# A change to a kernel

A Trainium2 kernel in raw Bass. Each change is traced through the code before it is run; then its result is given, and at the end why.

## The inputs

From the reference program:

~~~python
D_MODEL = 1024
BATCH = 1
SEQ = 256
DEPTH = 2
D_PLE = 256
HEAD_DIM = 64
FOX_WIDTH = D_MODEL // 2
FOX_HEADS = FOX_WIDTH // HEAD_DIM
HGRN_WIDTH = D_MODEL // 2
HGRN_HEADS = HGRN_WIDTH // HEAD_DIM
HGRN_KEY_DIM = HEAD_DIM
HGRN_VAL_DIM = HEAD_DIM
D_MIX = FOX_WIDTH + HGRN_WIDTH
IN_SPLIT_SIZES = (FOX_WIDTH, FOX_WIDTH, FOX_WIDTH, FOX_HEADS, HGRN_WIDTH, HGRN_WIDTH, HGRN_WIDTH, HGRN_WIDTH)
D_IN = sum(IN_SPLIT_SIZES)
IN_SPLIT_IDX = tuple(int(v) for v in np.cumsum(IN_SPLIT_SIZES)[:-1])
Q_BLOCK = 128
CHUNK = 64
D_FF = 2816
N_EXPERTS = 8
TOP_K = 2
D_EXPERT = 3584
N_DENSE = (DEPTH + 1) // 2
N_MOE = DEPTH // 2
EPS = 1e-6
kernel_name = "hybrid_fox_hgrn2_moe_ple_trunk"
_drawn_inputs = setup_inputs
def setup_inputs(seed: int = 0) -> dict:
    key = jax.random.key(seed)
    ks = jax.random.split(key, 21)
    def nrm(k, shape, scale):
        return jax.random.normal(k, shape, jnp.float32) * scale
    def gain(k, shape):
        return 1.0 + nrm(k, shape, 0.02)
    return {
        'x': nrm(ks[0], (BATCH, SEQ, D_MODEL), 1.0),
        'p': nrm(ks[1], (DEPTH, BATCH, SEQ, D_PLE), 1.0),
        'w_in': nrm(ks[2], (DEPTH, D_MODEL, D_IN), D_MODEL ** -0.5),
        'fox_gate_bias': 2.0 + nrm(ks[3], (DEPTH, FOX_HEADS), 0.5),
        'fox_out_gain': gain(ks[4], (DEPTH, FOX_WIDTH)),
        'hgrn_lb_logits': nrm(ks[5], (DEPTH, HGRN_WIDTH), 0.1),
        'hgrn_out_gain': gain(ks[6], (DEPTH, HGRN_WIDTH)),
        'w_out': nrm(ks[7], (DEPTH, D_MIX, D_MODEL), D_MIX ** -0.5),
        'mix_norm_gain': gain(ks[8], (DEPTH, D_MODEL)),
        'ffn_norm_gain': gain(ks[9], (DEPTH, D_MODEL)),
        'ple_norm_gain': gain(ks[10], (DEPTH, D_MODEL)),
        'w_ffn_gate': nrm(ks[11], (N_DENSE, D_MODEL, D_FF), D_MODEL ** -0.5),
        'w_ffn_up': nrm(ks[12], (N_DENSE, D_MODEL, D_FF), D_MODEL ** -0.5),
        'w_ffn_down': nrm(ks[13], (N_DENSE, D_FF, D_MODEL), D_FF ** -0.5),
        'w_router': nrm(ks[14], (N_MOE, D_MODEL, N_EXPERTS), D_MODEL ** -0.5),
        'w_exp_gate': nrm(ks[15], (N_MOE, N_EXPERTS, D_MODEL, D_EXPERT), D_MODEL ** -0.5),
        'w_exp_up': nrm(ks[16], (N_MOE, N_EXPERTS, D_MODEL, D_EXPERT), D_MODEL ** -0.5),
        'w_exp_down': nrm(ks[17], (N_MOE, N_EXPERTS, D_EXPERT, D_MODEL), D_EXPERT ** -0.5),
        'w_ple': nrm(ks[18], (DEPTH, D_PLE, D_MODEL), D_PLE ** -0.5),
        'w_ple_gate': nrm(ks[19], (DEPTH, D_MODEL, D_MODEL), D_MODEL ** -0.5),
        'final_norm_gain': gain(ks[20], (D_MODEL,)),
    }
def setup_inputs(seed=0):
    import zlib
    import numpy as np
    out = dict(_drawn_inputs(seed))
    spreads = {}
    factors = {'hgrn_out_gain': 4.846,
     'ple_norm_gain': 40.115,
     'final_norm_gain': 25.621,
     'ffn_norm_gain': 2.877,
     'fox_out_gain': 2.723}
    for name, (base, spread) in spreads.items():
        noise = np.random.default_rng([zlib.crc32(name.encode()), seed]).standard_normal(out[name].shape)
        drawn = base * np.exp(spread * noise) if base else spread * noise
        out[name] = __import__('jax').numpy.asarray(drawn.astype(out[name].dtype))
    for name, factor in factors.items():
        out[name] = (out[name] * factor).astype(out[name].dtype)
    return out
~~~

## The kernel

This version passes the check below. Parts that the changes do not touch are left out, as marked.

~~~python
from contextlib import ExitStack
import concourse.bass as bass
from concourse import mybir
P = 128
DEPTH = 2
SEQ = 256
TT = SEQ // P
D = 1024
KT = D // P
DPLE = 256
PKT = DPLE // P
HD = 64
# ... lines 13 to 20 left out
HALF = KT // 2
CHUNK = HALF * NC
# ... lines 23 to 31 left out
LEVELS = [1, 2, 4, 8, 16, 32, 64]
# ... lines 33 to 41 left out
COL = dict(fq=0, fk=W, fv=2 * W, fg=3 * W, hq=3 * W + NH, hf=4 * W + NH, hi=5 * W + NH, hg=6 * W + NH)
IN_ORDER = ["hg", "hf", "hq", "fq", "fk", "hi", "fv"]
# ... lines 44 to 77 left out
STATIC = static_chunks()
# ... lines 79 to 83 left out
def split_before(turn):
    return 4 * turn - (4 if turn > TURN_NORM[MOE_NORM] else 0)
# ... lines 86 to 91 left out
def trunk(nc, x, p, w_in, fox_gate_bias, fox_out_gain, hgrn_lb_logits, hgrn_out_gain, w_out,
# ... lines 93 to 95 left out
    with ctx:
# ... lines 97 to 108 left out
        uTh = sb("uTh", [P, KT, SEQ], F32R)
        uTl = sb("uTl", [P, KT, SEQ], F32R)
# ... lines 111 to 121 left out
        before = sb("before", [P, P])
        ones = sb("ones", [P, SEQ])
# ... lines 124 to 183 left out
        uTeh, uTel = uTh[:, :, 0:P], uTl[:, :, 0:P]
# ... lines 185 to 188 left out
        def bank(b, *shape):
            if len(shape) == 2:
                return psum[b][:, 0:shape[0] * shape[1]].rearrange("p (a b) -> p a b", a=shape[0])
            return psum[b][:, :]
# ... lines 193 to 219 left out
        hi_a = sem("hi_a")
# ... lines 221 to 228 left out
        small_in = sem("small_in")
# ... lines 230 to 233 left out
        consts = sem("consts")
# ... lines 235 to 237 left out
        zeroed = sem("zeroed")
        vec_T = sem("vec_T")
        vec_ready = sem("vec_ready")
        dchain = sem("dchain")
# ... lines 242 to 248 left out
        uh_ready = sem("uh_ready")
        uT_ready = sem("uT_ready")
# ... lines 251 to 257 left out
        tile0_in = sems("tile0_in", DEPTH)
# ... lines 259 to 284 left out
        def source(key):
# ... lines 286 to 288 left out
            if kind == "in":
                return rows_of(w_in[l], hf * HALF, HALF, COL[c], NC)
            if kind == "out":
                return rows_of(w_out[l], hf * HALF, HALF, c * NC, NC)
            if kind in ("fg", "fu"):
# ... lines 294 to 296 left out
                return rows_of(w, hf * HALF, HALF, c * NC, NC)
# ... lines 298 to 301 left out
            return rows_of(w_ple_gate[l], hf * HALF, HALF, c * NC, NC)
# ... lines 303 to 310 left out
        def _(sp):
            for t in range(TT):
                sp.dma_start(h[:, t, :], x[0, t * P:(t + 1) * P, :]).then_inc(x_in[t], 16)
            for n, key in enumerate(STATIC):
                src = source(key)
                if n == RAW:
# ... lines 317 to 319 left out
                    with nc.allow_non_contiguous_dma(reason="a few gate biases, one per partition"):
                        for c0 in (0, HD):
                            sp.dma_start(bias[c0:c0 + NH, :], fox_gate_bias.rearrange("l h -> h l")).then_inc(small_in, 16)
                    sp.dma_start(wr[:, :, :], w_router[0].rearrange("(k p) e -> p k e", p=P)).then_inc(small_in, 16)
# ... lines 324 to 326 left out
            def expert(i, e):
                for n, (kind, r, hf) in enumerate(EXP_ORDER):
# ... lines 329 to 332 left out
                    else:
                        w = w_exp_gate if kind == "g" else w_exp_up
                        src = w[0, bass.ds(e, 1), hf * HALF * P:(hf + 1) * HALF * P, r * NC:(r + 1) * NC]
                    s = (NSTATIC + n) % RAW
                    sp.dma_start(as_k(raw[:, s, :], 2 if kind == "d" else HALF),
# ... lines 338 to 357 left out
        def _(pool):
# ... lines 359 to 366 left out
            for t in (masks, before, pick):
                v = t[:, :, :] if len(t.shape) == 3 else t[:, :]
                nc.gpsimd.memset(v, 0.0).then_inc(zeroed, 1)
            nc.gpsimd.memset(causal[:, :], 0.0).then_inc(zeroed, 1)
            nc.gpsimd.memset(ones[:, :], 1.0).then_inc(zeroed, 1)
            nc.gpsimd.memset(scores[:, :, :, :], 0.0).then_inc(zeroed, 1)
            nc.gpsimd.iota(iota[:, :], pattern=[[1, P]], base=0, channel_multiplier=0,
                           allow_small_or_imprecise_dtypes=True).then_inc(consts, 1)
# ... lines 375 to 379 left out
            pool.wait_ge(zeroed, ZEROED)
            nc.gpsimd.affine_select(out=causal[:, :], in_=causal[:, :], compare_op=ALU.is_ge, fill=NEG,
                                    base=0, pattern=[[-1, P]], channel_multiplier=1).then_inc(consts, 1)
            nc.gpsimd.affine_select(out=before[:, :], in_=before[:, :], compare_op=ALU.is_ge, fill=1.0,
                                    base=0, pattern=[[-1, P]], channel_multiplier=1).then_inc(consts, 1)
            nc.gpsimd.affine_select(out=pick[:, :, :], in_=pick[:, :, :], compare_op=ALU.not_equal, fill=1.0,
                                    base=0, pattern=[[-1, NH], [0, P]], channel_multiplier=1).then_inc(consts, 1)
            pool.wait_ge(consts, 4)
            nc.gpsimd.affine_select(out=pick[:, :, :], in_=pick[:, :, :], compare_op=ALU.not_equal, fill=1.0,
                                    base=-HD, pattern=[[-1, NH], [0, P]], channel_multiplier=1).then_inc(consts, 1)
            nc.gpsimd.affine_select(out=masks[:, NL - 1, :], in_=masks[:, NL - 1, :], compare_op=ALU.not_equal,
                                    fill=1.0, base=0, pattern=[[-1, P]], channel_multiplier=1).then_inc(consts, 1)
            built = 6
            for i, m in enumerate(LEVELS):
                nb = P // (2 * m)
                v = masks[:, i, :].rearrange("p (b u m) -> p b u m", u=2, m=m)[:, :, 1, :]
                nc.gpsimd.affine_select(out=v, in_=v, compare_op=ALU.is_ge, fill=1.0, base=-m,
                                        pattern=[[-2 * m, nb], [0, m]], channel_multiplier=1).then_inc(consts, 1)
                built += 1
                pool.wait_ge(consts, built)
                nc.gpsimd.affine_select(out=v, in_=v, compare_op=ALU.is_ge, fill=0.0, base=0,
                                        pattern=[[-2 * m, nb], [0, m]], channel_multiplier=1).then_inc(consts, 1)
                built += 1
            assert built == CONSTS
# ... lines 404 to 425 left out
        def _(act):
# ... lines 427 to 444 left out
            def hi_upto(m):
                while ahead[0] <= min(m, NSTATIC - 1):
                    n = ahead[0]
                    act.wait_ge(filled[n % RAW], 16 * fills(n))
                    if n >= SPLIT:
                        act.wait_ge(consumed, n - SPLIT + 1)
                    nc.scalar.activation(whi[:, n % SPLIT, :], raw[:, n % RAW, :], ACT.Copy).then_inc(hi_a, 1)
                    ahead[0] += 1
            def hi_parts(turn, t):
                for q in range(2):
                    act.wait_ge(tmp_ready, 4 * turn + 2 * t + q + 1)
                    s = slice(t * P, (t + 1) * P)
                    nc.scalar.activation(uTh[:, 4 * q:4 * q + 4, s], uT[:, 4 * q:4 * q + 4, s], ACT.Copy).then_inc(uh_ready, 1)
# ... lines 458 to 473 left out
            def head_root(l, j):
                c = slice(j * NH, (j + 1) * NH)
                act.wait_ge(hms[l], j + 1)
                nc.scalar.activation(hy[:, c], hm[:, c], ACT.Ln).then_inc(hln[l], 1)
                act.wait_ge(hln[l], j + 1)
                nc.scalar.activation(hy[:, c], hy[:, c], ACT.Exp, scale=-0.5).then_inc(hry[l], 1)
            def head_hi(l, j):
                half, t = 1 - j // 2, j % 2
                act.wait_ge(tmp_ready, 4 * TURN_MIX[l] + j + 1)
                s = (slice(None), slice(4 * half, 4 * half + 4), slice(t * P, (t + 1) * P))
                nc.scalar.activation(uTh[s], uT[s], ACT.Copy).then_inc(uh_ready, 1)
            def mixer(l):
                first = STATIC.index(("in", l, "hg", 0))
# ... lines 487 to 490 left out
                hi_upto(first + 3)
                out_of(hgate[:, 0, :], bank(0), ACT.Silu, 1.0, tile0_in[l], 1)
                out_of(hgate[:, 1, :], bank(1), ACT.Silu, 1.0, consumed, first + 2)
                nc.scalar.preload_act_table(ACT.Sigmoid)
                hi_upto(first + 4)
                for c in range(2):
                    b = bank((3 + c) % 4, 2, SEQ)
                    act.wait_ge(consumed, first + 3 + c)
                    nc.scalar.activation(fT[:, 2 * c:2 * c + 2, :], b, ACT.Sigmoid)
                    nc.scalar.activation(keyT[:, 2 * c:2 * c + 2, :], b, ACT.Sigmoid, scale=-1.0).then_inc(proj_a[l], 1)
                    hi_upto(first + 5 + c)
# ... lines 502 to 509 left out
                hi_upto(first + 8)
                for j, (to, scale) in enumerate(((hqT, 1.0), (qT, HD ** -0.5), (kT, 1.0))):
                    for c in range(2):
                        u = 5 + 2 * j + c
                        out_of(to[:, 2 * c:2 * c + 2, :], bank(u % 4, 2, SEQ), ACT.Copy, scale, consumed, first + u)
                        hi_upto(first + u + (4 if j == 0 and c == 0 else 5))
                for par in range(2):
                    act.wait_ge(lev[l], 2 * (STEPS - 1) + par + 1)
                    nc.scalar.activation(cross[:, par::2, :], bank(step_bank(STEPS - 1) + par, NP, P), ACT.Copy).then_inc(cross_ready[l], 1)
                hi_upto(first + 16)
                out_of(hv[:, 0, :], bank(3), ACT.Copy, 1.0, tile0_in[l], 2)
                unit_exp(l, 0)
                unit_exp(l, 1)
                out_of(hv[:, 1, :], bank(0), ACT.Copy, 1.0, consumed, first + 12)
                hi_upto(first + 17)
                pT_out(l, 0)
                pT_out(l, 1)
                unit_exp(l, 2)
                unit_exp(l, 3)
                head_square(l, 0, HGRN_BANK[0], hgrn_o[l], 1)
                head_root(l, 0)
                head_square(l, 1, HGRN_BANK[1], hgrn_o[l], 2)
                out_of(fv[:, 0, :], bank(1), ACT.Copy, 1.0, tile0_in[l], 3)
                pT_out(l, 2)
                pT_out(l, 3)
                head_root(l, 1)
                unit_exp(l, 4)
                unit_exp(l, 5)
                head_hi(l, 0)
                out_of(fv[:, 1, :], bank(2), ACT.Copy, 1.0, consumed, first + 14)
                pT_out(l, 4)
                pT_out(l, 5)
                head_hi(l, 1)
                head_square(l, 2, FOX_BANK[0], fox_o[l], 1)
# ... lines 544 to 552 stand in the diff
                nc.scalar.activation(pT[0][:, :, :], bank(P_BANK[l], PKT, SEQ), ACT.Copy).then_inc(pT_hi[l], 1)
            def gate(l, t, n, *ready):
                act.wait_ge(*ready)
                nc.scalar.activation(sig[:, t, n * NC:(n + 1) * NC], bank(4 + 2 * t + n), ACT.Sigmoid).then_inc(ple_sig[l], 1)
            def turn_hi(i, r):
                act.wait_ge(exT_ps, i * EXR + (r + 1))
                nc.scalar.activation(exhT[r % 2][0], bank(4, 4, P), ACT.Copy).then_inc(exT_hi, 1)
            act.wait_ge(eps_ready, 1)
            for t in range(TT):
                act.wait_ge(x_in[t], 16)
                norm(0, t)
            for t in range(TT):
                hi_upto(t)
                hi_parts(TURN_NORM[0], t)
            mixer(0)
            out0 = STATIC.index(("out", 0, *OUT_ORDER[0]))
            nc.scalar.preload_act_table(ACT.Sqrt)
            hi_upto(out0 + 5)
            act.wait_ge(h_ready[1], 2)
            norm(1, 0)
            hi_upto(out0 + 6)
            hi_parts(TURN_NORM[1], 0)
            hi_upto(out0 + 7)
            act.wait_ge(h_ready[1], 4)
            norm(1, 1)
            nc.scalar.preload_act_table(ACT.Silu)
            hi_upto(out0 + 8)
# ... lines 580 to 582 left out
            def silu(r):
                n = ff_halves(r) * NC // 2
                end = done(("fg", 0, r, ff_halves(r) - 1))
                hi_upto(end + 1)
# ... lines 587 to 591 left out
            def hidden_hi(r):
                nt = 2 * ff_halves(r)
                hi_upto(done(("fg", 0, r + 1, 0) if r + 1 < FFR else ("fu", 0, r, ff_halves(r) - 1)) + 1)
# ... lines 595 to 602 left out
            hi_upto(pe0 - 1)
# ... lines 604 to 607 left out
            hi_upto(pe0 + 1)
# ... lines 609 to 611 left out
            hi_upto(pe0 + 2)
# ... lines 613 to 616 left out
            hi_upto(pe0 + 4)
            hi_parts(TURN_NORM[2], 1)
            gate(0, 0, 0, first_gate[0], 1)
            hi_upto(pe0 + 5)
# ... lines 621 to 625 left out
            hi_upto(pe0 + 6)
# ... lines 627 to 634 left out
            def hi(n, i):
# ... lines 636 to 638 left out
                nc.scalar.activation(whi[:, s % SPLIT, :], raw[:, s % RAW, :], ACT.Copy).then_inc(hi_a, 1)
# ... lines 640 to 649 left out
            hi_upto(NSTATIC - 1)
# ... lines 651 to 706 left out
        def _(dve):
# ... lines 708 to 722 left out
            def lo_upto(m):
                while split_to[0] <= min(m, NSTATIC - 1):
                    dve.wait_ge(hi_a, split_to[0] + 1)
                    lo_part(split_to[0])
                    split_to[0] += 1
            def norm_root(k, t):
                c = slice(t, t + 1)
# ... lines 730 to 736 left out
            def norm(k, t):
                norm_root(k, t)
                normed(t)
            def normed(t):
                V.tensor_scalar(un[:, t, :], h[:, t, :], ry[:, t:t + 1], rt[:, t:t + 1], ALU.mult, ALU.mult).then_inc(un_ready, 1)
# ... lines 742 to 750 left out
            def gains(turn, t, row):
                gained(turn, t, row)
                gains_rest(turn, t)
            def gained(turn, t, row):
                for q in range(2):
                    dve.wait_ge(uT_psum, 4 * turn + 2 * t + q + 1)
# ... lines 757 to 759 left out
            def gains_rest(turn, t):
                for q in range(2):
                    s = (slice(None), slice(4 * q, 4 * q + 4), slice(t * P, (t + 1) * P))
                    dve.wait_ge(uh_ready, split_before(turn) + 2 * t + q + 1)
                    V.tensor_tensor(uTl[s], uT[s], uTh[s].bitcast(F32), ALU.subtract).then_inc(uT_ready, 1)
# ... lines 765 to 783 left out
            def choose(t):
                c = slice(t * NE, (t + 1) * NE)
# ... lines 786 to 789 left out
                link(V.tensor_copy(topf[:, c], topi[:, c]))
                V.tensor_scalar(oh1[:, c], iota[:, 0:NE], topf[:, t * NE:t * NE + 1], None, ALU.is_equal).then_inc(dchain, 1)
                chain[0] += 1
                link(V.tensor_scalar(oh2[:, c], iota[:, 0:NE], topf[:, t * NE + 1:t * NE + 2], None, ALU.is_equal))
            def add_to_h(t, n, of, ready):
                hv_ = h[:, t, n * NC:(n + 1) * NC]
                V.tensor_tensor(hv_, of, hv_, ALU.add).then_inc(ready, 1)
            def halves(v, m):
                f = v.rearrange("p a b -> p (a b)").rearrange("p (b u m) -> p b u m", u=2, m=m)
                return f[:, :, 1, :], f[:, :, 0, :]
            def lower_bounds():
                dve.wait_ge(lb_exp, 1)
                link(V.tensor_tensor(lbc, lbb[:, 0:NP], lbb[:, NP:2 * NP], ALU.add))
                link(V.reciprocal(lbc, lbc))
                link(V.memset(lb[:, 0, :], 0.0))
                link(V.tensor_tensor(lb[:, 1, :], lbb[:, NP:2 * NP], lbc, ALU.mult))
                link(V.tensor_scalar(oml[:, :, :], lb[:, :, :], -1.0, 1.0, ALU.mult, ALU.add))
            def mixer(l):
                first = STATIC.index(("in", l, "hg", 0))
                lo_upto(first + 5)
                dve.wait_ge(proj_a[l], 4)
                if l == 1:
                    for m in range(NP):
                        V.tensor_scalar(fT[:, m, :], fT[:, m, :], oml[:, l, m:m + 1], lb[:, l, m:m + 1], ALU.mult, ALU.add).then_inc(dchain, 1)
                        chain[0] += 1
                    for m in range(NP):
                        V.tensor_scalar(keyT[:, m, :], keyT[:, m, :], oml[:, l, m:m + 1], None, ALU.mult).then_inc(
# ... lines 817 to 822 stand in the diff
                if l == 0:
                    lower_bounds()
                lo_upto(first + 6)
                for m in LEVELS[:-1]:
                    pair = spans[m].rearrange("p (b u) -> p b u", u=2)
                    link(V.tensor_tensor(spans[2 * m], pair[:, :, 0], pair[:, :, 1], ALU.mult))
                dve.wait_ge(fg_ln[l], 1)
                link(V.scalar_tensor_tensor(small_fg[0], small_fg[0], 0.0, small_fg[1], ALU.min, ALU.subtract))
                link(V.tensor_tensor_scan(small_fg[1], ones[:, :], small_fg[0], 0.0, ALU.mult, ALU.add))
                V.tensor_scalar(negc[:, :], small_fg[1], -1.0, None, ALU.mult).then_inc(negc_ready[l], 1)
                def unit_max(u):
                    t, par, heads = UNITS[u]
                    dve.wait_ge(logits[l], u + 1)
                    n = NC // len(heads)
                    s3 = bank(SBANK[u], len(heads), n)
                    cm = causal[:, :].unsqueeze(1).to_broadcast([P, len(heads), P])
                    link(V.tensor_tensor(s3[:, :, n - P:n], s3[:, :, n - P:n], cm, ALU.add))
                    c0 = t * NH + heads[0]
                    V.tensor_reduce(nmax[:, c0:c0 + 2 * len(heads) - 1:2], s3, AX, ALU.max, negate=True).then_inc(nmax_ready[l], 1)
                def decay(i):
                    m = LEVELS[i]
                    dve.wait_ge(lev[l], 2 * (i + 3))
                    pair = spans[m].rearrange("p (b u) -> p b u", u=2)
                    nb = NP * SEQ // (2 * m)
                    later, earlier = (pair[:, :, k].unsqueeze(2).to_broadcast([P, nb, m]) for k in (1, 0))
                    (_, kl), (qu, _) = halves(keyT, m), halves(qP, m)
# ... lines 849 to 867 left out
                def mean_square(j):
                    c = slice(j * NH, (j + 1) * NH)
# ... lines 870 to 878 left out
                def head_norm(j):
                    half, t = 1 - j // 2, j % 2
                    c = slice(j * NH, (j + 1) * NH)
                    dve.wait_ge(hms[l], j + 1)
                    dve.wait_ge(hry[l], j + 1)
                    refine(hm[:, c], hy[:, c], ht[:, c])
                    v = un[:, t, half * W:(half + 1) * W]
                    vt = v.rearrange("p (h d) -> p h d", h=NH)
                    y = hy[:, c].unsqueeze(2).to_broadcast([P, NH, HD])
                    if half == 0:
                        V.tensor_tensor(vt, bank(FOX_BANK[t], NH, HD), y, ALU.mult).then_inc(mix_ready[l], 1)
                    else:
                        link(V.tensor_tensor(vt, bank(HGRN_BANK[t], NH, HD), y, ALU.mult))
                        V.tensor_tensor(v, v, hgate[:, t, :], ALU.mult).then_inc(mix_ready[l], 1)
                def head_part(j):
                    half, t = 1 - j // 2, j % 2
                    return slice(None), slice(4 * half, 4 * half + 4), slice(t * P, (t + 1) * P)
                def head_gained(j):
                    half, t = 1 - j // 2, j % 2
                    row = (ROW_FOX if half == 0 else ROW_HGRN) + l * NP
                    dve.wait_ge(uT_psum, 4 * TURN_MIX[l] + j + 1)
                    g = vec[:, row:row + 4].unsqueeze(2).to_broadcast([P, 4, P])
                    V.tensor_tensor(uT[head_part(j)], bank((FOX_BANK if half == 0 else HGRN_BANK)[t], 4, P), g, ALU.mult).then_inc(tmp_ready, 1)
                def head_rest(j):
                    s = head_part(j)
                    dve.wait_ge(uh_ready, split_before(TURN_MIX[l]) + j + 1)
                    V.tensor_tensor(uTl[s], uT[s], uTh[s].bitcast(F32), ALU.subtract).then_inc(uT_ready, 1)
                lo_upto(first + 9)
# ... lines 907 to 912 stand in the diff
                decay(0)
                take(2)
                decay(1)
                take(3)
                lo_upto(first + 11)
                decay(2)
                take(4)
                decay(3)
                take(5)
                lo_upto(first + 12)
                decay(4)
                take(6)
                decay(5)
                take(7)
                lo_upto(first + 13)
                decay(6)
                take(8)
                lo_upto(first + 14)
                unit_max(0)
                unit_max(1)
                lo_upto(first + 15)
                unit_max(2)
                unit_max(3)
                lo_upto(first + 16)
                mean_square(0)
                unit_max(4)
# ... lines 939 to 956 stand in the diff
                dve.wait_ge(pT_hi[l], 1)
                V.tensor_tensor(pT[1][:, :, :], bank(P_BANK[l], PKT, SEQ), pT[0][:, :, :].bitcast(F32), ALU.subtract).then_inc(pT_rd[l], 1)
            def add_ple(l, t, n):
                dve.wait_ge(ple_sig[l], 2 * t + n + 1)
                s = slice(n * NC, (n + 1) * NC)
                link(V.tensor_tensor(prod[:, t, s], bank(2 * t + n), sig[:, t, s], ALU.mult))
                V.tensor_tensor(h[:, t, s], h[:, t, s], prod[:, t, s], ALU.add).then_inc(h_ready[3 * l + 3], 1)
            def first_vectors():
                dve.wait_ge(vec_T, 1)
                V.tensor_copy(vec[:, :], bank(0)[:, 0:P]).then_inc(vec_ready, 1)
                dve.wait_ge(vec_ready, 1)
# ... lines 968 to 977 stand in the diff
            l0, l1 = (vec[:, ROW_LB + l * NP:ROW_LB + (l + 1) * NP] for l in range(2))
            link(V.tensor_tensor(lbc, l0, l1, ALU.max))
# ... lines 980 to 987 stand in the diff
            dve.wait_ge(first_out[0], 1)
            add_to_h(0, 0, bank(0), h_ready[1])
            lo_upto(out0 + 4)
            dve.wait_ge(first_out[0], 2)
            add_to_h(0, 1, bank(2), h_ready[1])
            norm(1, 0)
            lo_upto(out0 + 5)
            gains(TURN_NORM[1], 0, norm_rows(1))
            dve.wait_ge(consumed, done(("out", 0, 0, 0)))
            add_to_h(1, 0, bank(1), h_ready[1])
            lo_upto(out0 + 6)
            dve.wait_ge(consumed, done(("out", 0, 1, 0)))
            add_to_h(1, 1, bank(3), h_ready[1])
            norm(1, 1)
            lo_upto(out0 + 7)
            gains(TURN_NORM[1], 1, norm_rows(1))
            def hidden(r):
                n = ff_halves(r) * NC // 2
                lo_upto(done(("fu", 0, r, ff_halves(r) - 1)) + 1)
                for t in range(TT):
                    dve.wait_ge(ffsil, 2 * r + t + 1)
                    dve.wait_ge(consumed, done(("fu", 0, r, ff_halves(r) - 1)))
                    V.tensor_tensor(ffh[t][:, 0:n], bank(2 + t)[:, 0:n], ffs[t][:, 0:n], ALU.mult).then_inc(ffh_ready, 1)
            def hidden_lo(r):
                nt = 2 * ff_halves(r)
                lo_upto(done(("fu", 0, r, ff_halves(r) - 1)) + (2 if r + 1 < FFR else 1))
# ... lines 1014 to 1022 left out
            lo_upto(pe0 - 1)
# ... lines 1024 to 1027 left out
            lo_upto(pe0)
# ... lines 1029 to 1033 left out
            lo_upto(pe0 + 1)
# ... lines 1035 to 1038 left out
            lo_upto(pe0 + 2)
            norm(2, 1)
            lo_upto(pe0 + 4)
            gains(TURN_NORM[2], 1, norm_rows(2))
            add_ple(0, 0, 0)
            lo_upto(pe0 + 5)
            add_ple(0, 0, 1)
            norm(3, 0)
            lo_upto(pe0 + 6)
# ... lines 1048 to 1052 left out
            def lo(n, i):
                dve.wait_ge(hi_a, i * EXP_LOADS + (NSTATIC + n + 1))
                lo_part(NSTATIC + n)
            mixer(1)
            lo_upto(NSTATIC - 1)
# ... lines 1058 to 1078 left out
            for t in range(TT):
                c = slice(t * NE, (t + 1) * NE)
# ... lines 1081 to 1084 left out
            for t in range(TT):
                c = slice(t * NE, (t + 1) * NE)
# ... lines 1087 to 1163 left out
        def _(pe):
            T = nc.tensor
# ... lines 1166 to 1168 left out
            def transposes(t):
                for q in range(2):
                    for c in range(4):
                        last = T.transpose(bank(4 + 2 * t + q, 4, P)[:, c, :], un[:, t, (4 * q + c) * P:(4 * q + c + 1) * P], ident[:, :])
                    last.then_inc(uT_psum, 1)
            def product(o, sth, stl, mvh, mvl, start, stop):
                T.matmul(o, sth, mvh, start=start, stop=False)
                T.matmul(o, sth, mvl, start=False, stop=False)
                return T.matmul(o, stl, mvh, start=False, stop=stop)
            def parts(n, k):
                return as_k(whi[:, n % SPLIT, :], k), as_k(wlo[:, n % RAW, :], k)
            def arrived(key):
                n = STATIC.index(key)
                pe.wait_ge(lo_ready, n + 1)
                return parts(n, source(key).shape[1])
            def one_tile(o, w, t, hf, nk):
                wh, wl = w
                s = slice(t * P, (t + 1) * P)
                for k in range(nk):
                    kk = hf * HALF + k
                    last = product(o, uTh[:, kk, s], uTl[:, kk, s], wh[:, k, :], wl[:, k, :], start=kk == 0, stop=kk == KT - 1)
# ... lines 1190 to 1194 left out
            def mixer(l):
# ... lines 1196 to 1206 left out
                def transposed(name, c, between=None):
                    o = bank(begin(), 2, SEQ)
                    wh, wl = arrived(("in", l, name, c))
                    for m in range(2):
                        s = slice(m * P, (m + 1) * P)
                        for k in range(KT):
                            last = product(o[:, m, :], wh[:, k, s], wl[:, k, s], uTh[:, k, :], uTl[:, k, :],
# ... lines 1214 to 1217 left out
                def quarter(name, b, t, hf):
                    last = one_tile(bank(b), arrived(("in", l, name, hf)), t, hf, HALF)
                    if t == TT - 1:
                        last.then_inc(consumed, 1)
                    elif hf == 1:
                        last.then_inc(tile0_in[l], 1)
                def forget(c0, n):
                    pe.wait_ge(wfg_in[l], 32)
                    for k in range(KT):
                        last = T.matmul(bank(2)[:, c0:c0 + n], wfg[:, k, :], uT[:, k, c0:c0 + n], start=k == 0, stop=k == KT - 1)
                    if c0 + n == SEQ:
                        last.then_inc(fgp[l], 1)
                def step(s):
# ... lines 1231 to 1238 left out
                    if 2 <= s < STEPS - 1:
                        m = LEVELS[s - 2]
                        for t in range(TT):
                            for hp in range(NP):
                                for par in range(2):
                                    b = bank(b0 + par, TT * NP, HD)
                                    r = slice(par * HD, (par + 1) * HD)
                                    later = qP[r, hp, t * P:(t + 1) * P].rearrange("p (b u m) -> p b u m", u=2, m=m)[:, :, 1, :]
                                    last = T.matmul(b[:, t * NP + hp, :], keyT[r, hp, t * P:(t + 1) * P], later, start=True, stop=True)
# ... lines 1248 to 1251 left out
                    for hp in range(NP):
                        for par in range(2):
                            b = bank(b0 + par, NP, P)
                            r = slice(par * HD, (par + 1) * HD)
                            last = T.matmul(b[:, hp, :], keyT[r, hp, ts_ * P:(ts_ + 1) * P],
# ... lines 1257 to 1259 left out
                def pair_logits(i):
                    if i == 0:
                        pe.wait_ge(consts, CONSTS)
# ... lines 1263 to 1270 left out
                    t, _, some = UNITS[u0]
                    n = NC // len(some)
                    for j in range(len(some)):
                        both = []
                        for u in (u0, u0 + 1):
                            both.append((bank(SBANK[u])[:, j * n:(j + 1) * n], slice(UNITS[u][1] * HD, (UNITS[u][1] + 1) * HD), UNITS[u][2][j]))
                        for o, r, hd in both:
                            T.matmul(o, qT[r, hd // 2, t * P:(t + 1) * P], kT[r, hd // 2, 0:n], start=True, stop=False)
                        for o, r, hd in both:
                            last = T.matmul(o, pick[r, hd, :], negc[r, 0:n], start=False, stop=True)
                            if j == len(some) - 1:
                                last.then_inc(logits[l], 1)
                def pair_turn(i):
                    for u in (2 * i, 2 * i + 1):
                        pe.wait_ge(probs_ready[l], sum(len(UNITS[k][2]) for k in range(u + 1)))
                        for c in range(4):
                            last = T.transpose(bank(SBANK[u], 4, P)[:, c, :], probs[u % 2][:, c * P:(c + 1) * P], ident[:, :])
                        last.then_inc(pT_psum[l], 1)
                def attend(t):
# ... lines 1290 to 1292 left out
                    for u in ((0, 1) if t == 0 else (2, 3, 4, 5)):
                        for i, hd in enumerate(UNITS[u][2]):
                            for kt in range(nk):
                                last = T.matmul(bank(FOX_BANK[t])[:, hd * HD:(hd + 1) * HD], probsT[u][:, i * nk + kt, :],
                                                fv[:, kt, hd * HD:(hd + 1) * HD], start=kt == 0, stop=kt == nk - 1)
                    last.then_inc(fox_o[l], 1)
                def recur(t):
                    pe.wait_ge(proj_a[l], 11 + t)
                    pe.wait_ge(lev_d[l], 2 * (STEPS - 1))
                    if t == 1:
                        pe.wait_ge(cross_ready[l], 2)
                    for hd in range(NH):
                        o = bank(HGRN_BANK[t])[:, hd * HD:(hd + 1) * HD]
                        if t == 1:
                            T.matmul(o, cross[:, hd, :], hv[:, 0, hd * HD:(hd + 1) * HD], start=True, stop=False)
                        last = T.matmul(o, scores[:, t, hd, :], hv[:, t, hd * HD:(hd + 1) * HD], start=t == 0, stop=True)
                    last.then_inc(hgrn_o[l], 1)
                def head_turn(j):
                    half, t = 1 - j // 2, j % 2
                    pe.wait_ge(mix_ready[l], j + 1)
                    for c in range(4):
                        k = 4 * half + c
                        last = T.transpose(bank((FOX_BANK if half == 0 else HGRN_BANK)[t], 4, P)[:, c, :],
                                           un[:, t, k * P:(k + 1) * P], ident[:, :])
                    last.then_inc(uT_psum, 1)
                def out_part(n, hf, t):
                    pe.wait_ge(uT_ready, split_before(TURN_MIX[l]) + 2 * (1 - hf) + t + 1)
                    wh, wl = arrived(("out", l, n, hf))
                    s = slice(t * P, (t + 1) * P)
                    for k in range(HALF):
                        kk = hf * HALF + k
                        last = product(bank(2 * n + t), uTh[:, kk, s], uTl[:, kk, s], wh[:, k, :], wl[:, k, :],
                                       start=hf == 1 and k == 0, stop=hf == 0 and k == HALF - 1)
                    if t == 1:
# ... lines 1327 to 1340 stand in the diff
                        forget(t * P, P)
                        if t == 0:
                            norm(3, 1)
                begin()
                for c in range(2):
                    transposed("hf", c)
                if l == 0:
                    forget(0, SEQ)
                for c in range(2):
                    transposed("hq", c)
                transposed("fq", 0, lambda: step(0))
                step(1)
                transposed("fq", 1, lambda: step(2))
                step(3)
                transposed("fk", 0, lambda: step(4))
                step(5)
                transposed("fk", 1, lambda: step(6))
                step(7)
                b0 = begin()
                quarter("hi", b0, 0, 0)
                step(8)
                b1 = begin()
                quarter("hi", b1, 1, 0)
                step(9)
                quarter("hi", b0, 0, 1)
                pair_logits(0)
                quarter("hi", b1, 1, 1)
                pair_logits(1)
                b0 = begin()
                quarter("fv", b0, 0, 0)
# ... lines 1371 to 1373 left out
                quarter("fv", b1, 1, 0)
                pair_logits(2)
                recur(1)
                quarter("fv", b0, 0, 1)
                pair_turn(1)
                head_turn(0)
                quarter("fv", b1, 1, 1)
# ... lines 1381 to 1386 left out
                pe.wait_ge(uT_ready, split_before(TURN_MIX[l]) + 2)
# ... lines 1388 to 1397 left out
            def turn_p(l):
                pe.wait_ge(p_in[l], 16)
                for t in range(TT):
                    for k in range(PKT):
                        last = T.transpose(bank(P_BANK[l], PKT, SEQ)[:, k, t * P:(t + 1) * P], pn[:, t, k * P:(k + 1) * P], ident[:, :])
                last.then_inc(pT_ps[l], 1)
            def embed(l, w, t):
                wh, wl = w
                s = slice(t * P, (t + 1) * P)
                for n in range(2):
                    c = slice(n * NC, (n + 1) * NC)
                    for k in range(PKT):
                        last = product(bank(2 * t + n), pT[0][:, k, s], pT[1][:, k, s], wh[:, k, c], wl[:, k, c],
# ... lines 1411 to 1413 left out
            def gated(l, chunk_in, turn_next):
                ready = split_before(TURN_NORM[3 * l + 2])
                pe.wait_ge(uT_ready, ready + 2)
                for n, hf in QUARTERS:
                    last = one_tile(bank(4 + n), chunk_in(1 + 2 * n + hf), 0, hf, HALF)
# ... lines 1419 to 1422 left out
                pe.wait_ge(uT_ready, ready + 4)
                for n, hf in QUARTERS:
                    one_tile(bank(6 + n), chunk_in(1 + 2 * n + hf), 1, hf, HALF).then_inc(consumed, 1)
# ... lines 1426 to 1429 left out
            T.transpose(bank(0)[:, 0:P], rows[:, :], ident[:, :]).then_inc(vec_T, 1)
# ... lines 1431 to 1433 left out
            def gate_up(kind, r, hf):
                b0 = 0 if kind == "fg" else 2
                both_tiles([bank(b0 + t) for t in range(TT)], arrived((kind, 0, r, hf)), hf, HALF)
            def turn_hidden(r):
                for t in range(TT):
                    pe.wait_ge(ffh_ready, 2 * r + t + 1)
                    for c in range(2 * ff_halves(r)):
                        last = T.transpose(bank(2 + t, 4, P)[:, c, :], ffh[t][:, c * P:(c + 1) * P], ident[:, :])
                    last.then_inc(ffT_ps, 1)
            def down_part(w, t, cc, c, of, start, stop):
                wh, wl = w
                for n in range(2):
                    s = slice(n * NC, (n + 1) * NC)
                    last = product(bank(4 + 2 * t + n), of[0][:, t, cc, :], of[1][:, t, cc, :], wh[:, c, s], wl[:, c, s],
                                   start=start, stop=stop)
                return last
            def down(r):
                pe.wait_ge(ffT_ready, 2 * r + 2)
                for hf in range(2):
                    w = arrived(("fd", 0, r, hf))
# ... lines 1454 to 1457 left out
            for t in range(TT):
                pe.wait_ge(uT_ready, split_before(TURN_NORM[1]) + 2 * t + 2)
                for kind, b0 in (("fg", 0), ("fu", 2)):
                    for hf in range(2):
                        last = one_tile(bank(b0 + t), arrived((kind, 0, 0, hf)), t, hf, HALF)
# ... lines 1463 to 1476 left out
            for t in range(TT):
                last = one_tile(bank(t)[:, 0:NC // 2], arrived(("fg", 0, L, 0)), t, 0, KT)
# ... lines 1479 to 1482 left out
            both_tiles([bank(2 + t)[:, 0:NC // 2] for t in range(TT)], arrived(("fu", 0, L, 0)), 0, KT)
            for t in range(TT):
                for hf in range(2):
                    w = arrived(("fd", 0, L - 1, hf))
# ... lines 1487 to 1495 left out
                w = arrived(("fd", 0, L, 0))
# ... lines 1497 to 1504 left out
            for t in range(TT):
                embed(0, arrived(PLE0[0]), t)
            gated(0, lambda k: arrived(PLE0[k]), lambda: norm(3, 0))
            mixer(1)
            pe.wait_ge(small_in, 48)
            turn_p(1)
            for t in range(TT):
# ... lines 1512 to 1514 left out
                for k in range(KT):
                    last = T.matmul(bank(0)[:, t * NE:(t + 1) * NE], uT[:, k, t * P:(t + 1) * P], wr[:, k, :], start=k == 0, stop=k == KT - 1)
# ... lines 1517 to 1520 left out
            T.matmul(bank(RANKS)[:, 0:NE], before[:, :], s0, start=True, stop=True)
            T.matmul(bank(RANKS)[:, NE:2 * NE], one, s0, start=True, stop=False)
            T.matmul(bank(RANKS)[:, NE:2 * NE], before[:, :], s1, start=False, stop=True)
            T.matmul(bank(RANKS)[:, 2 * NE:3 * NE], one, s0, start=True, stop=False)
            T.matmul(bank(RANKS)[:, 2 * NE:3 * NE], one, s1, start=False, stop=True).then_inc(ranks, 1)
            def rows_of_item(i):
                pe.wait_ge(sel_ready, i * 2 + 2)
                for t in range(TT):
                    last = T.matmul(bank(7)[:, 0:1], sel[:, t, :], iitem[:, 2 + t:3 + t], start=t == 0, stop=t == TT - 1)
                last.then_inc(row_ps, 1)
            def turn_tokens(i):
                pe.wait_ge(xg_in, i * 16 + 16)
                for q in range(2):
                    for c in range(4):
                        k = 4 * q + c
                        last = T.transpose(bank(TOKENS[q], 4, P)[:, c, :], xg[:, k * P:(k + 1) * P], ident[:, :])
# ... lines 1537 to 1542 left out
            with pe.Fori(0, n_items) as i:
                def chunk_in(n, k):
                    pe.wait_ge(lo_ready, i * EXP_LOADS + (NSTATIC + n + 1))
                    return parts(NSTATIC + n, k)
                def turn(r):
                    pe.wait_ge(exh_ready, i * EXR + (r + 1))
                    for c in range(4):
                        last = T.transpose(bank(4, 4, P)[:, c, :], exh[r % 2][:, c * P:(c + 1) * P], ident[:, :])
# ... lines 1551 to 1553 left out
                for n, (kind, r, hf) in enumerate(EXP_ORDER):
                    if kind == "d":
# ... lines 1556 to 1559 left out
                        wh, wl = chunk_in(n, 2)
                        end = n == EXP_LOADS - 1
                        for c, q in [(c, q) for c in range(2) for q in range(2)]:
                            cc = 2 * hf + c
                            s = slice(q * NC, (q + 1) * NC)
                            last = product(bank(5 + q), exhT[r % 2][0][:, cc, :], exhT[r % 2][1][:, cc, :], wh[:, c, s], wl[:, c, s],
                                           start=r == 0 and cc == 0, stop=end and c == 1)
                    else:
                        if hf == 0 and r >= 2:
                            pe.wait_ge(exh_ready, i * EXR + (r - 1))
                        wh, wl = chunk_in(n, HALF)
                        for k in range(HALF):
                            kk = hf * HALF + k
                            last = product(bank((0 if kind == "g" else 2) + r % 2), uTeh[:, kk, :], uTel[:, kk, :],
                                           wh[:, k, :], wl[:, k, :], start=kk == 0, stop=kk == KT - 1)
                    last.then_inc(consumed, 1)
                    if kind == "g" and hf == 0 and r >= 1:
                        turn(r - 1)
# ... lines 1578 to 1581 left out
                    if n == LAST_UP + 1:
                        turn(EXR - 1)
            def tail_in(k):
                pe.wait_ge(lo_ready, n_items * EXP_LOADS + (NSTATIC + k + 1))
                return parts(NSTATIC + k, PKT if k == 0 else HALF)
# ... lines 1587 to 1593 left out
UNITS = [(0, 0, [0, 2, 4, 6]), (0, 1, [1, 3, 5, 7]),
# ... lines 1595 to 1604 left out
ZEROED = 6
CONSTS = 6 + 2 * len(LEVELS)
# ... lines 1607 to 1628 left out
~~~

## The check

Each version is built for the chip and then run in the instruction-level simulator with its race detector on. The run must end, and the outputs must be finite and agree with the reference within bounds. A version can fail by a data race, a semaphore race, a deadlock, NaN or inf, wrong values, a read of memory that it has not written, or a refusal by the build. The simulator fills memory that was never written with NaN and refuses most reads of bytes that still belong to an earlier tile.

## Change 1, to the kernel above

~~~diff
--- before.py
+++ after.py
@@ -544,9 +544,11 @@
                 if l == 1:
                     act.dma_start(gainrow, ffn_norm_gain[1].rearrange("(a d) -> a d", a=1).to_broadcast([P, D])).then_inc(gainrow_in, 16)
                 head_root(l, 2)
+                hi_upto(first + 18)
                 head_square(l, 3, FOX_BANK[1], fox_o[l], 2)
+                head_root(l, 3)
                 head_hi(l, 2)
-                head_root(l, 3)
+                hi_upto(first + 19)
                 head_hi(l, 3)
             def p_hi(l):
                 act.wait_ge(pT_ps[l], 1)
@@ -817,6 +819,9 @@
                             key_ready if m == NP - 1 else dchain, 1)
                         chain[0] += 0 if m == NP - 1 else 1
                 dve.wait_ge(fgp[l], 1)
+                if l == 0:
+                    dve.wait_ge(small_in, 48)
+                    dve.wait_ge(zeroed, ZEROED)
                 link(V.tensor_scalar(small_fg[0], bank(2)[:, 0:SEQ], bias[:, l:l + 1], None, ALU.add))
                 link(V.tensor_scalar(small_fg[1], small_fg[0], -1.0, None, ALU.mult))
                 V.tensor_tensor(small_fg[1], small_fg[1], small_fg[0], ALU.min).then_inc(fg_abs[l], 1)
@@ -907,6 +912,8 @@
                 dve.wait_ge(proj_a[l], 6)
                 V.tensor_tensor(qP, hqT, fT, ALU.mult).then_inc(x_ready[l], 1)
                 dve.wait_ge(x_ready[l], 1)
+                if l == 0:
+                    dve.wait_ge(consts, CONSTS)
                 take(0)
                 lo_upto(first + 10)
                 take(1)
@@ -939,18 +946,20 @@
                 unit_max(5)
                 head_norm(0)
                 mean_square(1)
+                lo_upto(first + 17)
                 head_norm(1)
                 head_gained(0)
-                lo_upto(first + 17)
                 head_rest(0)
                 head_gained(1)
                 head_rest(1)
                 mean_square(2)
                 head_norm(2)
+                lo_upto(first + 18)
                 mean_square(3)
+                head_norm(3)
                 head_gained(2)
-                head_norm(3)
                 head_rest(2)
+                lo_upto(first + 19)
                 head_gained(3)
                 head_rest(3)
             def p_lo(l):
@@ -968,10 +977,10 @@
             norm(0, 0)
             norm_root(0, 1)
             first_vectors()
+            normed(1)
             gained(TURN_NORM[0], 0, norm_rows(0))
             lo_upto(0)
             gains_rest(TURN_NORM[0], 0)
-            normed(1)
             lo_upto(1)
             gained(TURN_NORM[0], 1, norm_rows(0))
             gains_rest(TURN_NORM[0], 1)
@@ -980,8 +989,6 @@
             V.tensor_tensor(lba[:, 0:NP], l0, lbc, ALU.subtract).then_inc(dchain, 1)
             chain[0] += 1
             V.tensor_tensor(lba[:, NP:2 * NP], l1, lbc, ALU.subtract).then_inc(lb_max, 1)
-            dve.wait_ge(small_in, 48)
-            dve.wait_ge(consts, CONSTS)
             mixer(0)
             out0 = STATIC.index(("out", 0, *OUT_ORDER[0]))
             lo_upto(out0 + 3)
@@ -1327,14 +1334,39 @@
                         last.then_inc(consumed, 1)
                     elif hf == 0:
                         last.then_inc(first_out[l], 1)
+                def early_tile(b):
+                    s = slice(0, P)
+                    for hf in range(2):
+                        pe.wait_ge(uh_ready, 2)
+                        pe.wait_ge(hi_a, hf + 1)
+                        wh, _ = parts(hf, HALF)
+                        for k in range(HALF):
+                            kk = hf * HALF + k
+                            T.matmul(bank(b), uTh[:, kk, s], wh[:, k, :], start=kk == 0, stop=False)
+                    _, wl = arrived(("in", l, "hg", 0))
+                    for k in range(HALF):
+                        T.matmul(bank(b), uTh[:, k, s], wl[:, k, :], start=False, stop=False)
+                    pe.wait_ge(uT_ready, 2)
+                    for hf in range(2):
+                        wh, _ = parts(hf, HALF)
+                        for k in range(HALF):
+                            T.matmul(bank(b), uTl[:, hf * HALF + k, s], wh[:, k, :], start=False, stop=False)
+                    _, wl = arrived(("in", l, "hg", 1))
+                    for k in range(HALF):
+                        last = T.matmul(bank(b), uTh[:, HALF + k, s], wl[:, k, :], start=False, stop=k == HALF - 1)
+                    last.then_inc(tile0_in[l], 1)
                 turn = TURN_NORM[3 * l]
-                pe.wait_ge(uT_ready, split_before(turn) + 2)
+                if l == 1:
+                    pe.wait_ge(uT_ready, split_before(turn) + 2)
                 for t in range(TT):
                     if t == 1:
                         pe.wait_ge(uT_ready, split_before(turn) + 4)
                     b = begin()
-                    for hf in range(2):
-                        quarter("hg", b, t, hf)
+                    if l == 0 and t == 0:
+                        early_tile(b)
+                    else:
+                        for hf in range(2):
+                            quarter("hg", b, t, hf)
                     if l == 1:
                         if t == 0:
                             pe.wait_ge(h_ready[3], 3)
~~~

### Trace

1. The hunks, in order.
 - ACT `mixer`: `hi_upto(first + 18)` and `hi_upto(first + 19)` are added, and `head_root(l, 3)` moves ahead of `head_hi(l, 2)`. Touches `whi`, `hi_a`, `hy`, `hry`.
 - DVE `mixer`: for l == 0, waits on `small_in` 48 and `zeroed` 6 before the `bias` add.
 - DVE: for l == 0, a wait on `consts` CONSTS before `take(0)`.
 - DVE mixer tail: `lo_upto(first + 17)` moves earlier, `lo_upto(18)` and `lo_upto(19)` are added, `head_norm(3)` goes before `head_gained(2)`.
 - DVE start: `normed(1)` moves before `gained(..., 0, ...)`.
 - DVE: the two waits before `mixer(0)` go.
 - PE: `early_tile(b)` replaces the two `hg` quarters of tile 0 for l == 0. The `uT_ready` +2 wait remains only for l == 1.

2. ACT look-ahead: can `hi_upto(first + 18)` block for ever? It waits `consumed >= n - SPLIT + 1` and `filled`. SPLIT is not printed, but older calls bound it. `IN_ORDER` gives 14 chunks, first+0 to first+13, so first+14 to first+17 are the `out` chunks. `hi_upto(first + 17)` stands before `pT_out(l, 0)` and `unit_exp(l, 2)`. On the PE, `pair_turn(1)`, which needs those exponentials, precedes `quarter("fv", b1, 1, 1)`, so at that call `consumed` cannot be counted on beyond first+13. Hence first+18-SPLIT <= first+13, and SPLIT >= 5. Then n = first+18 needs at most first+14. That value was already awaited by ACT in `out_of(fv[:, 1, :], ..., consumed, first + 14)`.

3. With SPLIT = 5, n = first+19 would need first+15, the first `out` chunk. That chunk is an hf == 1 part (`start=hf == 1 and k == 0`), and waits for the half made by `head_rest(0)` and `head_rest(1)`. Both precede `lo_upto(18)` on DVE, and its weights come from `lo_upto(first + 14)`. No cycle follows. The spacing `first + u + 5` after `consumed` first+u points to SPLIT = 6, where first+14 suffices. The raw slot fills are bounded by the same early call; their wait lines are left out.

4. For l == 1, do first+18 and first+19 reach expert chunks? `min(m, NSTATIC - 1)` caps both look-ahead loops. That line closes it.

5. ACT against DVE in the tail, by hand. ACT: root(2), hi(18), square(3), root(3), head_hi(2), hi(19), head_hi(3). DVE: mean_square(2), norm(2), lo(18), mean_square(3), norm(3), gained(2), rest(2), lo(19), gained(3), rest(3).
 - `head_norm(2)` needs `hry` 3, from root(2), which needs `hms` 3: available.
 - lo(18) needs `hi_a`, whose ACT instruction is next after root(2).
 - mean_square(3) follows square(3). root(3) needs `hms` 4; norm(3) needs `hry` 4. Both come before any `tmp_ready` use.
 - Had root(3) stayed behind `head_hi(2)`, norm(3) would have waited on root(3), root(3) on `head_hi(2)`, and that on gained(2) behind norm(3). The ACT move breaks exactly that cycle.

6. Does attend(1), source of `fox_o` 2, depend on gained(2)? Before the change mean_square(3) already ran before gained(2), so attend(1) could not have depended on it. `head_norm(3)` writes `un[:, 1, 0:W]` and reads bank FOX_BANK[1]; gained(2) concerns t = 0 and FOX_BANK[0]. The columns of `hm`, `hy`, `ht` are separate per j. The early `lo_upto(first + 17)` needs `hi_upto(17)`, which ACT issues before `head_square(l, 0, ...)`, so mean_square(1) already lies after it.

7. The moved constants: who reads `bias`, `ones`, `masks`, `causal` or `scores` on DVE before the new waits? `bias` is first read directly after `small_in` 48. Two bias loads and `wr` give 3 x 16 = 48, so the wait is the full total. `ones` is read in the scan, after `zeroed` 6. Increments on `zeroed`: masks, before, pick, causal, ones, scores, six in all. The scan's input needs only the memset of `ones`, which later selects do not alter.

8. `consts` now precedes `take(0)`. The count is iota, causal, before, pick, second pick and identity = 6, plus 14, equal to CONSTS. `unit_max`, which reads `causal`, and `decay` come later. The pool waited for `zeroed` before its selects, so `scores` is ordered too. `lower_bounds` and the `spans` products name none of these. `iota` in `choose` runs much later. PE does not lean on the DVE wait for `pick`: `pair_logits(0)` waits `consts` itself, and the router waits `small_in` 48. The body of `take` is left out, but it stands after the wait.

9. `normed(1)`: inputs `ry` and `rt` column 1 come from `norm_root(0, 1)`, issued two calls earlier, just as `norm` puts `normed` directly after the root. `un[:, 1, :]` has no earlier user on DVE. PE can transpose tile 1 into banks 6 and 7 sooner, apart from banks 4 and 5 which gained(0) reads.

10. `early_tile`: what does `uh_ready` 2 promise? ACT runs `hi_upto(0)`, `hi_parts(TURN_NORM[0], 0)`, `hi_upto(1)`, `hi_parts(..., 1)`. The first two increments cover k 0-3 and 4-7 of tile 0. `hi_a` 1 and 2 cover chunks 0 and 1 on the same in-order engine; the opening `hi_upto(t)` and `lo_upto(0)`, `lo_upto(1)` treat 0 and 1 as these `hg` halves. So `uTh` and `whi` are written before they are read.

11. Was bank 0 protected by the dropped `uT_ready` wait? The vector transpose wrote bank 0 and DVE reads it in `first_vectors`. DVE then waits `vec_ready` 1 before `gained`, which raises `tmp_ready`, on which ACT's `hi_parts` waits before raising `uh_ready`. The chain orders PE's first write behind that read, so no PSUM collision arises.

12. Arithmetic: 8 of `uTh*wh`, 4 of `uTh*wl` for chunk 0, 8 of `uTl*wh`, 4 of `uTh*wl` for chunk 1: 24, as in two quarters of 4 products of 3. `start` is true only at kk == 0, `stop` only on the last. The Trainium skill's PSUM page says the first matmul clears the bank's written bits and the rest accumulate; one group is open in bank 0. Operands are the same SBUF types and shapes as `product` takes.

13. Waits and counts: `arrived(hg, 0)` needs `lo_ready` 1, from `lo_upto(0)`; `uT_ready` 2 from gains_rest(0); `arrived(hg, 1)` from `lo_upto(1)`. None depends on `early_tile`. `gained(..., 1, ...)` needs tile 1's transposes, which must precede the t == 1 wait on 4; those call lines are left out. `tile0_in[l]` rises once, as the hf == 1 quarter did; tile 0 never raised `consumed`. Slots 0 and 1 of `whi` cannot be refilled until tile 1 raises `consumed`.

14. Weighing: the riskiest access is the early matmul on bank 0 and `uTh`, closed by `pe.wait_ge(uh_ready, 2)` with the `vec_ready` chain behind it. The tail reorder is consistent on both engines. Remaining doubt lies in omitted fill waits. The forecast is a pass.

Verdict before the run: it passes the check (chance of passing: 88 in 100).

### Result

The version passed the check. It also gave the right result on a Trainium2 chip.

## Why change 1 passed

A near version failed with a data race:

~~~text
RaceCondition: Single-core race (core 0)
READ(ones) without proper synchronization with prior op WRITE(ones) which is Pool instruction #16, but this READ is only synchronized with Pool instructions through #11.
Prior Instruction I-841 :  PL Memset out=[dt.float32@ones_set:[[256, 128], [1, 256]]] mode=Const constant=1065353216  update:S[zeroed]++1
[cut]
~~~

From that version to this one:

~~~diff
--- before.py
+++ after.py
@@ -822,4 +822,5 @@
                 if l == 0:
                     dve.wait_ge(small_in, 48)
+                    dve.wait_ge(zeroed, ZEROED)
                 link(V.tensor_scalar(small_fg[0], bank(2)[:, 0:SEQ], bias[:, l:l + 1], None, ALU.add))
                 link(V.tensor_scalar(small_fg[1], small_fg[0], -1.0, None, ALU.mult))
~~~

The place most easily broken is the first DVE read of the Pool-built constants. The passing kernel stood `dve.wait_ge(consts, CONSTS)` before `mixer(0)`. Pool issues its selects after `pool.wait_ge(zeroed, ZEROED)`, so that wait also covered the memset of `ones`.

The change moves the `consts` wait to just before `take(0)`. The scan `link(V.tensor_tensor_scan(small_fg[1], ones[:, :], ...))` comes earlier. In the new version `dve.wait_ge(zeroed, ZEROED)` stands before it. Six memsets (`masks`, `before`, `pick`, `causal`, `ones`, `scores`) raise `zeroed` by 1 each and ZEROED is 6, so the full total includes `ones`.

The near version lacks exactly that line. Its message names the pair: a read of `ones` against the write by Pool instruction #16, memset I-841, which updates `zeroed`. The read was synchronized only through Pool #11. `small_in` counts DMAs issued on the SP queue, and by the message the waits that were left did not reach the memset of `ones`.

`causal` is read by DVE only in `unit_max`, after the moved `consts` wait. The deciding rule comes from the code and the message; the Trainium skill agrees that engines are ordered only through semaphores. Whether the near version would read stale `ones` on a chip was not run.

The trace in hindsight. The forecast was right. Step 7 decided it: it listed `ones` as read in the scan "after `zeroed` 6", counted the six increments, and noted that the scan needs only the memset. That is the pair in the near version's message. Step 8 closed the remaining constants, with 6 + 14 equal to CONSTS. 

The tail order of step 5, the 24 matmuls of step 12 and the bank 0 chain of step 11 recount correctly. Step 3 left the raw slot fills to lines left out and inferred SPLIT from call spacing; step 13 left the tile 1 transposes to unseen lines. The pass settles both doubts for the simulator, and the right result on the chip shows no hang there.

To carry over. When a single early wait on a late semaphore is moved down or split, list every buffer it covered indirectly, and check that each reader now above it has a wait reaching that buffer's writer.
